# Two-layer diffusion trunk: latent attention, mLSTM, gated recurrence and MLP

A Trainium2 kernel in Tile, and a series of changes to it. Each change is traced through the code, then its result is given.

Each of two layers modulates the normalized stream `x` into 16 split tiles `u` and projects them. It then runs a gated recurrence (`lru`), an mLSTM and latent attention, adds their outputs back through `out_proj`, and ends with an MLP. Matrix products run on TensorE, most as three passes over high and low parts, into PSUM tiles of tag `p2` (three slots) and `p1` (two slots); VectorE and ScalarE evacuate most of them into slots of the tags `u`, `z`, `lx`, `ls` and `aw`. The branches are Python generators, and `weave` always advances the one whose summed yields are smallest, which fixes the code order of the instructions. Semaphores and slots are derived from that order, so a tile that finds every slot of its tag held waits until an earlier tile has been released by its last readers.

## The inputs

The reference program's inputs, by name, type and shape:

~~~text
x: float32 [1, 512, 1024]
c: float32 [1, 1024]
ctx: float32 [1, 256, 1024]
c_ctx: float32 [1024]
w_mod: float32 [2, 1024, 6144]
b_mod: float32 [2, 6144]
w_in: float32 [2, 1024, 2000]
mla_g_q: float32 [2, 256]
mla_w_uq: float32 [2, 256, 768]
mla_g_kv: float32 [2, 128]
mla_w_ukv: float32 [2, 128, 1024]
ml_gate_bias: float32 [2, 16]
lru_conv_w: float32 [2, 4, 256]
lru_conv_b: float32 [2, 256]
lru_w_a: float32 [2, 2, 4, 64, 64]
lru_b_a: float32 [2, 2, 256]
lru_w_x: float32 [2, 2, 4, 64, 64]
lru_b_x: float32 [2, 2, 256]
lru_lam: float32 [2, 2, 256]
w_out: float32 [2, 1024, 1024]
w_ff1: float32 [2, 1024, 4096]
w_ff2: float32 [2, 4096, 1024]
final_g: float32 [1024]
~~~

## The kernel

This version passes the check below. Parts that the changes do not touch are left out, as marked.

~~~python
from contextlib import ExitStack
import numpy as np
import concourse.bass as bass
import concourse.tile as tile
from concourse import mybir
from concourse._compat import with_exitstack
F32 = mybir.dt.float32
F32R = mybir.dt.float32r
I32 = mybir.dt.int32
AF = mybir.ActivationFunctionType
OP = mybir.AluOpType
AX = mybir.AxisListType
PSUM = bass.MemoryType.PSUM
L = 2
D = 1024
NK = 8
SEQ = 512
CTX = 256
T = CTX + SEQ
NB = T // 128
NF = 32
FB = 4
EPS = 1e-6
H = 4
NOPE = 128
ROPE = 64
VD = 128
QR = 256
KVR = 128
SCALE = (NOPE + ROPE) ** -0.5
DH = 64
GRID_W = 64
NEG = -1e30
COL_CONVW, COL_CONVB, COL_BA, COL_BX, COL_LAM = 0, 8, 10, 14, 18
COL_GQ, COL_GKV, COL_GB, COL_BMOD = 22, 24, 25, 26
NCOL_L = 74
COL_FG = L * NCOL_L
COL_C = COL_FG + 8
NCOLS = COL_C + 16
CST_ID, CST_COS, CST_SIN, CST_MASK = 0, 128, 128 + SEQ, 128 + 2 * SEQ
NCST = 1408
BOTH = [(0, CTX), (CTX, T)]
LAT = [(CTX, T)]
HALVES = [(CTX, CTX + SEQ // 2), (CTX + SEQ // 2, T)]
PO = 1024 - T
@with_exitstack
def trunk_kernel(ctx, tc, ins, out, dbg=None):
    nc = tc.nc
    dma = nc.sync.dma_start
    act = nc.scalar.activation
    V = nc.vector
    mm = nc.tensor.matmul
    const = ctx.enter_context(tc.tile_pool(name="const", bufs=1))
    wp = ctx.enter_context(tc.tile_pool(name="wp", bufs=3))
    sl = ctx.enter_context(tc.tile_pool(name="sl", bufs=1))
    sp = ctx.enter_context(tc.tile_pool(name="sp", bufs=2))
    pp = ctx.enter_context(tc.tile_pool(name="pp", bufs=1, space=PSUM))
    dp = ctx.enter_context(tc.tile_pool(name="dp", bufs=1, space=bass.MemoryType.DRAM))
    gdma = nc.gpsimd.dma_start
    SLOTS = {"u": 16, "z": 16, "lx": 4, "ls": 4, "aw": 3}
    SB = 3120
    def slot(tag, name, dt=F32, shape=None):
        return view(sl.tile([128, SB // 4], dt, tag=tag, bufs=SLOTS[tag], name=name), shape)
    def view(t, shape):
        if shape is None:
            return t[:, :T]
        n = int(np.prod(shape))
        names = "abcd"[:len(shape)]
        return t[:, :n].rearrange(f"p ({' '.join(names)}) -> p {' '.join(names)}",
                                  **{c: v for c, v in zip(names[1:], shape[1:])})
    def ps2(name="p2"):
        return pp.tile([128, 1024], F32, tag="p2", bufs=3, name=name)
    def ps1(name="p1"):
        return pp.tile([128, 512], F32, tag="p1", bufs=2, name=name)
    def dump(key, ap):
        if dbg is not None and key in dbg:
            dma(dbg[key], ap)
    ident = const.tile([128, 128], F32, name="ident")
    dma(ident, ins["cst"][:, CST_ID:CST_ID + 128])
    cols = const.tile([128, NCOLS], F32, name="cols")
    dma(cols, ins["cols"])
    x = [const.tile([128, T], F32, name=f"x{k}") for k in range(NK)]
    cst = const.tile([128, NCST - 128], F32, name="cst")
    cosT, sinT = cst[:, 0:SEQ], cst[:, SEQ:2 * SEQ]
    mask = cst[:, 2 * SEQ:2 * SEQ + 256].rearrange("p (d t) -> p d t", d=2)
    ones = const.tile([128, 1], F32, name="ones")
    nc.any.memset(ones, 1.0)
    fold = const.tile([128, 2], F32, name="fold")
    V.reduce_sum(fold, ident.rearrange("p (j r) -> p r j", j=4)[:, 0:2], axis=AX.X)
    def col(l, c):
        return cols[:, l * NCOL_L + c:l * NCOL_L + c + 1]
    def run(g):
        for _ in g:
            pass
    def chain(*gens):
        for g in gens:
            yield from g
    def slow(g, f):
        for c in g:
            yield f * c
    def weave(*gens):
        at = [[0.0, i, g] for i, g in enumerate(gens)]
        while any(e[2] is not filler for e in at):
            e = min(at)
            c = next(e[2], None)
            if c is None:
                at.remove(e)
            else:
                e[0] += c
                yield c
    def split_raw(src, shape):
        raw = wp.tile(shape, F32, tag="raw", bufs=3, name="raw")
        dma(raw, src)
        hi = wp.tile(shape, F32R, tag="whi", name="whi")
        lo = wp.tile(shape, F32R, tag="wlo", name="wlo")
        nc.scalar.copy(hi, raw)
        V.tensor_tensor(lo, raw, hi.bitcast(F32), op=OP.subtract)
        return hi, lo
    def split_act(src, a, b, tag, name, shape=None, tag2=None):
        hi = slot(tag, name + "h", F32R, shape)
        lo = slot(tag2 or tag, name + "l", F32R, shape)
        h, w = (hi[:, a:b], lo[:, a:b]) if shape is None else (hi, lo)
        nc.scalar.copy(h, src)
        V.tensor_tensor(w, src, h.bitcast(F32), op=OP.subtract)
        return hi, lo
    PASSES = ((0, 0), (0, 1), (1, 0))
    def mm3(dst, w, r, first, last):
        for i, (a, b) in enumerate(PASSES):
            mm(dst, w[a], r[b], start=first and i == 0, stop=last and i == 2)
    def dense(ps, wk, rk, segs, M=128):
        n = len(wk)
        for k in range(n):
            for i, (a, b) in enumerate(PASSES):
                for t0, t1 in segs:
                    mm(ps[:M, PO + t0:PO + t1], wk[k][a], rk[k][b][:, t0:t1],
                       start=(k == 0 and i == 0), stop=(k == n - 1 and i == 2))
            yield 1e-3 * (segs[-1][1] - segs[0][0]) * 1.3
    def rsqrt(v, n):
        s = sp.tile([128, 2, 24], F32, tag="rsq", bufs=2, name="rsq")
        y, t = s[:, 0, :n], s[:, 1, :n]
        V.tensor_scalar(t.bitcast(I32), v.bitcast(I32), 1, None, op0=OP.arith_shift_right)
        V.tensor_scalar(y.bitcast(I32), t.bitcast(I32), -1.0, float(0x5F1FFFF9), op0=OP.mult, op1=OP.add)
        V.tensor_tensor(t, y, y, op=OP.mult)
        V.tensor_tensor(t, t, v, op=OP.mult)
        V.tensor_scalar(t, t, -0.703952253, 0.703952253 * 2.38924456, op0=OP.mult, op1=OP.add)
        V.tensor_tensor(y, y, t, op=OP.mult)
        V.tensor_tensor(t, y, y, op=OP.mult)
        V.tensor_tensor(t, t, v, op=OP.mult)
        V.tensor_scalar(v, t, 0.375, -1.25, op0=OP.mult, op1=OP.add)
        V.tensor_tensor(t, t, v, op=OP.mult)
        V.scalar_tensor_tensor(y, t, 1.875, y, op0=OP.add, op1=OP.mult)
        return y
    class Norm:
        def __init__(self, segs, n, name):
            self.segs, self.n, self.name = segs, n, name
            self.acc = None
        def add(self, c, segs=None):
            a, e = (segs or self.segs)[0][0], (segs or self.segs)[-1][1]
            if self.acc is None:
                self.acc, self.has = slot("z", self.name + "acc"), set()
            if a not in self.has:
                self.has.add(a)
                act(self.acc[:, a:e], c[:, a:e], AF.Square)
            else:
                sq = slot("aw", self.name + "sq")
                act(sq[:, a:e], c[:, a:e], AF.Square)
                V.tensor_tensor(self.acc[:, a:e], self.acc[:, a:e], sq[:, a:e], op=OP.add)
        def columns(self, seg, out=None):
            a, e = seg
            nb = (e - a) // 128
            ps = ps1("nps")
            for i in range(nb):
                mm(ps[:, i:i + 1], self.acc[:, a + 128 * i:a + 128 * i + 128], ones, start=True, stop=True)
            v = sp.tile([128, 24], F32, tag="rsv", bufs=2, name="rsv")
            V.tensor_scalar(v[:, :nb], ps[:, :nb], 1.0 / self.n, EPS, op0=OP.mult, op1=OP.add)
            return ps, rsqrt(v[:, :nb], nb)
        def rinv(self, seg):
            ps, y = self.columns(seg)
            for i in range((seg[1] - seg[0]) // 128):
                mm(ps[:, 128 * i:128 * i + 128], y[:, i:i + 1].to_broadcast([128, 128]), ident, start=True, stop=True)
            return ps[:, :seg[1] - seg[0]]
    cs = const.tile([128, NK, 32], F32, name="cs")
    nc.any.memset(cs, 0.0)
    act(cs[:, :, 0:2], cols[:, COL_C:COL_C + 16].rearrange("p (k r) -> p k r", r=2), AF.Silu)
    modv = [const.tile([128, 6, NK, 2], F32, name=f"mod{l}") for l in range(L)]
    def mod_vec(l, v, pace):
        ps = ps1("modp")
        for k in range(NK):
            w = wp.tile([128, D], F32, tag="raw", bufs=3, name="modw")
            dma(w, ins["w_mod"][l, k * 128:(k + 1) * 128, v * D:(v + 1) * D])
            for j in range(4):
                mm(ps[32 * j:32 * j + 32, :256], cs[:, k, :], w[:, 256 * j:256 * j + 256],
                   start=(k == 0), stop=(k == NK - 1))
            if k < NK - 1:
                yield pace
        st = sp.tile([128, 256], F32, tag="vw", bufs=2, name="modst")
        V.tensor_copy(st, ps[:, :256])
        pt = ps1("modt")
        for hh in range(2):
            nc.tensor.transpose(pt[:, 128 * hh:128 * hh + 128], st[:, 128 * hh:128 * hh + 128], ident)
        b0 = l * NCOL_L + COL_BMOD + v * NK
        for hh in range(2):
            o = modv[l][:, v].rearrange("p (j e) r -> p e j r", e=2)[:, hh]
            i0 = pt[:, 128 * hh:128 * hh + 128].rearrange("p (j r) -> p j r", j=4)[:, :, 0:2]
            i1 = cols[:, b0:b0 + NK].rearrange("p (j e) -> p e j", e=2)[:, hh].unsqueeze(2).to_broadcast([128, 4, 2])
            V.tensor_tensor(o, i0, i1, op=OP.add)
        if v in (1, 4):
            V.tensor_scalar(modv[l][:, v], modv[l][:, v], 1.0, None, op0=OP.add)
        yield pace
    def mod_load(l, v, j, tags):
        ws = []
        for i, tag in enumerate(tags):
            w = slot(tag, "modw", shape=[2, 256])
            dma(w, ins["w_mod"][l, 256 * i:256 * i + 256, v * D + 256 * j:v * D + 256 * j + 256]
                .rearrange("(k p) c -> p k c", p=128))
            ws.append(w)
        return ws
    def mod_block(l, v, j, ws):
        ps = ps1("modp")
        for k in range(NK):
            mm(ps[32 * (k % 4):32 * (k % 4) + 32, :256], cs[:, k, :], ws[k // 2][:, k % 2], start=(k < 4), stop=(k >= 4))
        st = sp.tile([128, 256], F32, tag="vw", bufs=2, name="modst")
        V.tensor_copy(st, ps[:, :256])
        pt = ps1("modt")
        b0 = l * NCOL_L + COL_BMOD + v * NK + 2 * j
        for hh in range(2):
            mm(pt[:, 2 * hh:2 * hh + 2], st[:, 128 * hh:128 * hh + 128], fold, start=True, stop=True)
        V.tensor_tensor(modv[l][:, v, 2 * j:2 * j + 2], pt[:, 0:4].rearrange("p (h r) -> p h r", r=2),
                        cols[:, b0:b0 + 2].unsqueeze(2).to_broadcast([128, 2, 2]), op=OP.add)
        if v in (1, 4):
            V.tensor_scalar(modv[l][:, v, 2 * j:2 * j + 2], modv[l][:, v, 2 * j:2 * j + 2], 1.0, None, op0=OP.add)
    def cond(seg):
        return 1 if seg[0] == 0 else 0
    def new_u():
        return [(slot("u", "uh", F32R), slot("u", "ul", F32R)) for _ in range(NK)]
    def modulated(l, v, segs, norm):
        u = new_u()
        for s in segs:
            modulate(l, v, s, norm.rinv(s), range(NK), u)
        return u
    def modulate(l, v, s, rinv, chunks, u):
        r, Q = cond(s), slice(*s)
        for k in chunks:
            xn = slot("aw", "xn")
            scale, shift = [modv[l][:, v + i, k, r:r + 1] for i in (1, 0)]
            V.scalar_tensor_tensor(xn[:, Q], x[k][:, Q], scale, rinv, op0=OP.mult, op1=OP.mult)
            hi, lo = u[k]
            act(hi[:, Q], xn[:, Q], AF.Identity, bias=shift)
            V.scalar_tensor_tensor(lo[:, Q], xn[:, Q], shift, hi[:, Q].bitcast(F32), op0=OP.add, op1=OP.subtract)
    def gated_add(l, v, m, ps, segs):
        for s in segs:
            r = cond(s)
            V.scalar_tensor_tensor(x[m][:, s[0]:s[1]], ps[:, PO + s[0]:PO + s[1]],
                                   modv[l][:, v, m, r:r + 1], x[m][:, s[0]:s[1]],
                                   op0=OP.mult, op1=OP.add)
    def wchunks(hl):
        return [(hl[0][:, k], hl[1][:, k]) for k in range(NK)]
    def out_proj(l, part, y, sweeps, norm=None):
        for segs in sweeps:
            for mp in range(NK // 2):
                w = split_raw(ins["w_outc"][l, part, mp], [128, 2, 4, 128])
                for mi in range(2):
                    m = 2 * mp + mi
                    ps = ps2("outp")
                    yield from dense(ps, [(w[0][:, mi, i], w[1][:, mi, i]) for i in range(4)], y, segs)
                    gated_add(l, 2, m, ps, segs)
                    if norm is not None:
                        norm.add(x[m], segs)
    class First:
        def __init__(self, wks, rk, Ms):
            self.wks, self.rk, self.Ms = wks, rk, Ms
            self.ps = [ps2("first") for _ in wks]
        def step(self, s, k):
            for ps, wk, M in zip(self.ps, self.wks, self.Ms):
                for i, (a, b) in enumerate(PASSES):
                    mm(ps[:M, PO + s[0]:PO + s[1]], wk[k][a][:, :M], self.rk[k][b][:, s[0]:s[1]],
                       start=(k == 0 and i == 0), stop=(k == NK - 1 and i == 2))
    def in_chunk(l, u, c, segs, got, M=128):
        w = wchunks(split_raw(ins["w_inc"][l, c], [128, NK, 128]))
        ps = ps2("inp")
        yield from dense(ps, [(a[:, :M], b[:, :M]) for a, b in w], u, segs, M)
        got(ps)
    def in_gates(l, u, z):
        z["kg"] = slot("z", "kg")
        z["spare"] = [slot("lx", "xp", shape=[SB // 4]) for _ in range(2)]
        z["xb"] = [t[:, :T + 6] for t in z["spare"]]
        for xp in z["xb"]:
            nc.any.memset(xp[:, 0:2], 0.0)
            nc.any.memset(xp[:, CTX + 2:CTX + 5], 0.0)
            nc.any.memset(xp[:, T + 5:T + 6], 0.0)
        w = [wchunks(split_raw(ins["w_inc"][l, c], [128, NK, 128])) for c in range(3)]
        first = First(w, u, [80, 128, 128])
        yield first
        act(z["kg"][:80], first.ps[0][:80, PO:], AF.Identity, bias=col(l, COL_GB)[:80])
        for xp, ps in zip(z["xb"], first.ps[1:]):
            nc.scalar.copy(xp[:, 2:2 + CTX], ps[:, PO:PO + CTX])
            nc.scalar.copy(xp[:, CTX + 5:T + 5], ps[:, PO + CTX:])
    def in_kvq(l, u, z, t0):
        z["kt"] = [slot("z", "kt", shape=[NB, 128]) for _ in range(2)]
        z["vt"] = [slot("z", "vt", shape=[NB, 2, DH + 1]) for _ in range(2)]
        for t in z["vt"]:
            nc.any.memset(t[:, :, :, DH:DH + 1], 1.0)
        for half in range(2):
            ws = [split_raw(ins["w_inkv"][l, half, i], [128, 4, 256]) for i in range(2)]
            for b in range(NB):
                ps = ps2("kvp")
                for k in range(NK):
                    w = ws[k // 4]
                    bs = slice(128 * b, 128 * b + 128)
                    mm3(ps[:, :256], (u[k][0][:, bs], u[k][1][:, bs]),
                        (w[0][:, k % 4], w[1][:, k % 4]), k == 0, k == NK - 1)
                    if k % 2:
                        yield 0.66
                for p in range(2):
                    pv = ps[:, 128 * p:128 * p + 128]
                    if half == 0:
                        nc.scalar.copy(z["kt"][p][:, b], pv)
                    else:
                        nc.scalar.copy(z["vt"][p][:, b, :, 0:DH], pv.rearrange("p (h d) -> p h d", h=2))
        z["q"] = [slot("z", "mlq") for _ in range(2)]
        for c in range(2):
            yield from in_chunk(l, u, 3 + c, BOTH if t0 == 0 else LAT,
                                lambda ps: act(z["q"][c][:, t0:], ps[:, PO + t0:], AF.Copy, scale=DH ** -0.5))
    def in_mla(l, u, z, t0):
        lat = BOTH if t0 == 0 else LAT
        z["ckv"] = slot("z", "ckv")
        def got_kv(ps):
            nc.scalar.copy(z["ckv"], ps[:, PO:])
            norm = Norm(BOTH, KVR, "ckvn")
            norm.add(z["ckv"])
            for s in BOTH:
                V.scalar_tensor_tensor(z["ckv"][:, s[0]:s[1]], z["ckv"][:, s[0]:s[1]], col(l, COL_GKV), norm.rinv(s),
                                       op0=OP.mult, op1=OP.mult)
        yield from in_chunk(l, u, 9, BOTH, got_kv)
        norm = Norm(lat, QR, "cqn")
        z["cq"] = []
        for c in range(2):
            def got(ps):
                norm.add(ps[:, PO:])
                g = col(l, COL_GQ + c)
                hi, lo = slot("z", "cqh", F32R), slot("z", "cql", F32R)
                act(hi[:, t0:], ps[:, PO + t0:], AF.Copy, scale=g)
                V.scalar_tensor_tensor(lo[:, t0:], ps[:, PO + t0:], g, hi[:, t0:].bitcast(F32),
                                       op0=OP.mult, op1=OP.subtract)
                z["cq"].append((hi, lo))
            yield from in_chunk(l, u, 10 + c, lat, got)
        qs = sp.tile([128, 2, NB], F32, tag="qsc", bufs=1, name="qsc")
        for s in lat:
            b = slice(s[0] // 128, s[1] // 128)
            _, y = norm.columns(s)
            V.tensor_scalar(qs[:, 0, b], y, SCALE, None, op0=OP.mult)
            V.tensor_scalar(qs[:, 1, b], y, -SCALE, None, op0=OP.mult)
        z["qsc"] = qs
        yield 0.5
    def in_outgates(l, u, z, t0):
        mla_keys(l, z)
        z["o"] = [slot("z", "o") for _ in range(2)]
        lat = BOTH if t0 == 0 else LAT
        for c in range(2):
            yield from in_chunk(l, u, 7 + c, lat,
                                lambda ps: act(z["o"][c][:, t0:], ps[:, PO + t0:], AF.Tanh, scale=0.5))
        for c in range(2):
            def got(ps):
                g = slot("aw", "gelu")
                act(g[:, t0:], ps[:, PO + t0:], AF.Gelu_apprx_tanh)
                V.tensor_tensor(z["gb"][c][:, t0:], z["gb"][c][:, t0:], g[:, t0:], op=OP.mult)
                dump(f"yC{c}.{l}", z["gb"][c])
            yield from in_chunk(l, u, 5 + c, lat, got)
    def lru(l, z, t0):
        wl = wp.tile([128, 2, 2, 2, 128], F32, tag="raw", bufs=3, name="lruw")
        dma(wl, ins["w_lru"][l])
        lam = cols[:, l * NCOL_L + COL_LAM:l * NCOL_L + COL_LAM + 4]
        t = sp.tile([128, 6, 4], F32, tag="lrus", bufs=1, name="lrus")
# ... lines 374 to 388 left out
        hb = sp.tile([128, 8], F32, tag="lrub", bufs=1, name="lrub")
# ... lines 390 to 451 left out
    R = 36
    def ml_gates(l, z):
# ... lines 454 to 503 left out
        P = slice(0, 4)
        V.tensor_copy(w2[P, 0:128], r[P, 0:128])
        V.tensor_tensor(c3(w2[P, 128:]), c3(r[P, 128:]), bc(m[P, 127:T - 1:128], NB - 1), op=OP.add)
        P = slice(32, 36)
# ... lines 508 to 523 left out
        wold = sp.tile([128, 2, 2, NB], F32, tag="wold", bufs=1, name="wold")
# ... lines 525 to 534 left out
        rd = dp.tile([2, 4, T], F32, name=f"r{l}")
# ... lines 536 to 539 left out
    def mlstm(l, z, t0):
        b0 = t0 // 128
        r, colt, wold = z["r"], z["colt"], z["wold"]
        def ccol(i, off, d, h, b):
            c = off + 32 * d + h
            return colt[i][:, b, c:c + 1]
# ... lines 546 to 555 left out
        C = [view(t, [2, NB, DH + 1]) for t in z["spare"][4:6]]
        for i in range(NB - 1):
            for d in range(2):
                b, nb = order[d][i], order[d][i + 1]
                vw = sp.tile([128, H, DH + 1], F32, tag="vw", bufs=2, name="vw")
# ... lines 561 to 581 left out
        B = slice(b0, NB)
        for h in range(H):
# ... lines 584 to 590 left out
            for d in range(2):
# ... lines 592 to 609 left out
                nd = sp.tile([128, NB, DH + 1], F32, tag="nd", bufs=2, name="nd")
                n3 = lambda ps, b_, e_: ps[:, 65 * b_:65 * e_].rearrange("p (b c) -> p b c", c=65)
                spans = [(b0, NB)] if first < b0 else [(a, e) for a, e in ((b0, first), (first + 1, NB)) if a < e]
                for a, e in spans:
                    V.tensor_tensor(nd[:, a:e], n3(pi, a, e),
                                    colt[1][:, a:e, 32 * d + h:32 * d + h + 1].to_broadcast([128, e - a, DH + 1]),
                                    op=OP.mult)
                    V.tensor_tensor(nd[:, a:e], nd[:, a:e], n3(pn, a, e), op=OP.add)
                if first >= b0:
                    V.tensor_copy(nd[:, first], pn[:, 65 * first:65 * first + 65])
                yield 1.2
                den = sp.tile([128, NB, 1], F32, tag="den", bufs=2, name="den")
# ... lines 622 to 624 left out
                V.reciprocal(den[:, B], den[:, B])
                rb = den[:, B].to_broadcast([128, nbl, DH])
                if d == 0:
                    V.tensor_tensor(hsum[p][:, B, j], nd[:, B, 0:DH], rb, op=OP.mult)
                else:
                    V.tensor_tensor(nd[:, B, 0:DH], nd[:, B, 0:DH], rb, op=OP.mult)
                    V.tensor_tensor(hsum[p][:, B, j], hsum[p][:, B, j], nd[:, B, 0:DH], op=OP.add)
                yield 0.8
        ms = sp.tile([128, 1, NB, H], F32, tag="hms", bufs=1, name="hms")
        for p in range(2):
            sq = slot("aw", "hsq", shape=[NB, 2, DH])
            act(sq[:, B], hsum[p][:, B], AF.Square)
            V.reduce_sum(ms[:, 0, B, 2 * p:2 * p + 2], sq[:, B], axis=AX.X)
        V.tensor_scalar(ms[:, 0, B], ms[:, 0, B], 4.0 / DH, 4.0 * EPS, op0=OP.mult, op1=OP.add)
        ri = rsqrt(ms[:, 0, B].rearrange("p b h -> p (b h)"), nbl * H).rearrange("p (b h) -> p b h", h=H)
        yield 1.5
        for h in range(H):
            p, j = h // 2, h % 2
            V.tensor_tensor(hsum[p][:, B, j], hsum[p][:, B, j],
                            ri[:, :, h:h + 1].to_broadcast([128, nbl, DH]), op=OP.mult)
            yield 0.4
        for c in range(2):
            pt = ps2("hT")
            for b in range(b0, NB):
                nc.tensor.transpose(pt[:, PO + 128 * b:PO + 128 * b + 128],
                                    hsum[c][:, b].rearrange("p h d -> p (h d)"), ident)
            V.scalar_tensor_tensor(z["o"][c][:, t0:], z["o"][c][:, t0:], 1.0, pt[:, PO + t0:], op0=OP.add, op1=OP.mult)
            dump(f"yB{c}.{l}", z["o"][c])
            yield 1.3
    def wsl(w, a):
        return w[0][:, a:a + 128], w[1][:, a:a + 128]
    def mla_keys(l, z):
        kr, sw = [view(t, None) for t in z["spare"][6:8]]
        kg = z["kg"]
        for g in range(2):
            gdma(kr[64 * g:64 * g + 64], kg[0:64])
        for g in range(4):
            gdma(sw[32 * g:32 * g + 32, CTX:], kg[32 * (1 - g % 2):32 * (1 - g % 2) + 32, CTX:])
        z["krsw"] = kr, sw
    def mla_queries(l, z, t0):
        lat = BOTH if t0 == 0 else LAT
        wr = split_raw(ins["w_uqr"][l], [128, 1024])
        wn = split_raw(ins["w_uqn"][l], [128, 1024])
        wuk = split_raw(ins["w_uk"][l], [128, 512])
        z["qr"], z["qk"], qn = [], [], {}
        def rotary(p):
            x0, x1 = ps2("qrp"), ps2("qrp")
            yield from dense(x0, [wsl(wr, 256 * c + 128 * p) for c in range(2)], z["cq"], lat)
            yield from dense(x1, [wsl(wr, 512 + 256 * c + 128 * p) for c in range(2)], z["cq"], LAT)
            xr, sw = slot("aw", "xr"), slot("aw", "sw")
            if t0 == 0:
                nc.scalar.copy(xr[:, :CTX], x0[:, PO:PO + CTX])
            V.tensor_tensor(sw[:, CTX:], x1[:, PO + CTX:], sinT, op=OP.mult)
            V.tensor_tensor(xr[:, CTX:], x0[:, PO + CTX:], cosT, op=OP.mult)
            V.tensor_tensor(xr[:, CTX:], xr[:, CTX:], sw[:, CTX:], op=OP.add)
            for j in range(2):
                a, b = slice(64 * j, 64 * j + 64), slice(64 - 64 * j, 128 - 64 * j)
                t = slot("u", "qr", F32R)
                nc.scalar.copy(t[a, t0:], xr[a, t0:])
                V.tensor_tensor(t[b, t0:], xr[a, t0:], t[a, t0:].bitcast(F32), op=OP.subtract)
                z["qr"].append(t)
        def nope(h):
            ps = ps2("qnp")
            yield from dense(ps, [wsl(wn, 512 * c + 128 * h) for c in range(2)], z["cq"], lat)
            qn[h] = split_act(ps[:, PO + t0:], t0, T, "u", "qn")
        def latent(h):
            ps = ps2("qkp")
            yield from dense(ps, [wsl(wuk, 128 * h)], [qn.pop(h)], lat)
            z["qk"].append(split_act(ps[:, PO + t0:], t0, T, "uuzz"[h], "qk"))
        def tokens():
            pt = ps2("ckvT")
            for b in range(NB):
                nc.tensor.transpose(pt[:, PO + 128 * b:PO + 128 * b + 128], z["ckv"][:, 128 * b:128 * b + 128], ident)
            z["ckvT"] = split_act(pt[:, PO:], 0, T, "u", "ckvT")
            z["ckvn"] = split_act(z["ckv"], 0, T, "u", "ckv")
            yield 1.0
        def keys():
            kr, sw = z["krsw"]
            V.tensor_tensor(sw[:, CTX:], sw[:, CTX:], sinT, op=OP.mult)
            V.tensor_tensor(kr[:, CTX:], kr[:, CTX:], cosT, op=OP.mult)
            V.tensor_tensor(kr[:, CTX:], kr[:, CTX:], sw[:, CTX:], op=OP.add)
            z["kr"] = split_act(kr, 0, T, "z", "krhl")
            dump(f"kr.{l}", kr)
            yield 1.0
        yield from chain(nope(0), rotary(0), latent(0), nope(1), tokens(), rotary(1), latent(1), nope(2), keys(),
                         nope(3), latent(2), latent(3))
    def attention(l, z, t0):
        lat = BOTH if t0 == 0 else LAT
        ckv, ckvT, kr = z["ckvn"], z["ckvT"], z["kr"]
        raw = wp.tile([128, 512], F32, tag="raw", bufs=3, name="raw")
# ... lines 715 to 717 left out
        def scores(b):
            h, hp, qs, nkey = b["h"], b["hp"], b["qs"], b["nkey"]
            qb = qs.start // 128
            ks = [sg for sg in BOTH if sg[1] <= nkey]
            S = ps2("S")
            for i, (wa, ra) in enumerate(PASSES):
                for a, e in ks:
                    mm(S[:, PO + a:PO + e], z["qk"][h][wa][:, qs], ckv[ra][:, a:e], start=(i == 0), stop=False)
            for a, e in ks:
                mm(S[:, PO + a:PO + e], z["qr"][h][:, qs], kr[0][:, a:e], start=False, stop=False)
            for a, e in ks:
                mm(S[:, PO + a:PO + e], z["qr"][h][hp, qs], kr[1][hp, a:e], start=False, stop=True)
            Sv = S[:, PO:PO + nkey]
            mx = sp.tile([128, 4], F32, tag="mx", bufs=4, name="mx")
            V.reduce_max(mx[:, 0:1], Sv, axis=AX.X)
            V.tensor_tensor(mx[:, 1:2], mx[:, 0:1], z["qsc"][:, 1, qb:qb + 1], op=OP.mult)
            pr = slot("aw", "pr")
            act(pr[:, :nkey], Sv, AF.Exp, scale=z["qsc"][:, 0, qb:qb + 1], bias=mx[:, 1:2], accum_out=mx[:, 2:3])
            V.reciprocal(mx[:, 3:4], mx[:, 2:3])
            V.tensor_scalar(pr[:, :nkey], pr[:, :nkey], mx[:, 3:4], None, op0=OP.mult)
            b["pr"] = pr
        def transpose(b):
            nkb, qi, pr = b["nkey"] // 128, b["qi"], b["pr"]
            if qi == 0:
                b["g"]["pT"] = [(slot("lx", "pTh", F32R, [3, 256]), slot("ls", "pTl", F32R, [3, 256]))
                                for _ in range((nkb + 2) // 3)]
            pt = ps2("pT")
            for k in range(nkb):
                nc.tensor.transpose(pt[:, PO + 128 * k:PO + 128 * k + 128], pr[:, 128 * k:128 * k + 128], ident)
            ptv = pt[:, PO:PO + 128 * nkb].rearrange("p (b q) -> p b q", q=128)
            for i, (th, tl) in enumerate(b["g"]["pT"]):
                n = min(3, nkb - 3 * i)
                oh = th[:, :n, 128 * qi:128 * qi + 128]
                nc.scalar.copy(oh, ptv[:, 3 * i:3 * i + n])
                V.tensor_tensor(tl[:, :n, 128 * qi:128 * qi + 128], ptv[:, 3 * i:3 * i + n], oh.bitcast(F32),
                                op=OP.subtract)
        def values(b):
            g, nkb, hd = b["g"], b["nkey"] // 128, b["head"]
            if "ol" not in hd:
                hd["ol"] = (slot("u", "olh", F32R), slot("u", "oll", F32R))
            ol, g0 = hd["ol"], g["g0"]
# ... lines 759 to 764 left out
            if b["last"]:
                ps = ps2("yA")
                run(dense(ps, [wsl(wuv, VD * b["h"])], [ol], lat))
                z["yA"].append(split_act(ps[:, PO + t0:], t0, T, "zuuz"[b["h"]], "yA"))
        blocks = []
        for h in range(H):
            head = {}
            for s0, s1 in lat:
                for g0 in range(s0, s1, 256):
                    g = {"g0": g0}
                    for qi in range(2):
                        q0 = g0 + 128 * qi
                        blocks.append({"h": h, "hp": slice(64 * (h % 2), 64 * (h % 2) + 64), "qs": slice(q0, q0 + 128),
                                       "nkey": CTX if s0 == 0 else T, "g": g, "qi": qi, "head": head,
                                       "last": q0 + 128 == T})
        n = len(blocks)
        for i in range(n + 2):
            if i < n:
                scores(blocks[i])
                yield 2.0 * blocks[i]["nkey"] / T
            if 0 <= i - 1 < n:
                transpose(blocks[i - 1])
                yield 1.2 * blocks[i - 1]["nkey"] / T
            if 0 <= i - 2 < n and blocks[i - 2]["qi"] == 1:
                values(blocks[i - 2])
                yield 1.9 * blocks[i - 2]["nkey"] / T + blocks[i - 2]["last"]
    def mlp(l, segs, sweeps, u, norm):
        t0 = segs[0][0]
        flat = [s for sw in sweeps for s in sw]
        def act2(f, ps):
            t = slot("aw", "hrelu")
            act(t[:, t0:], ps[:, PO + t0:], AF.Relu)
            act(t[:, t0:], t[:, t0:], AF.Square)
            hi = slot("z", "hh", F32R)
            lo = slot("lx" if f % 2 else "ls", "hl", F32R)
            V.tensor_copy(hi[:, t0:], t[:, t0:])
            V.tensor_tensor(lo[:, t0:], t[:, t0:], hi[:, t0:].bitcast(F32), op=OP.subtract)
            return hi, lo
        def ff1(f):
            hs = []
            if f == 0:
                first = First([wchunks(split_raw(ins["w_ff1c"][l, i], [128, NK, 128])) for i in range(3)], u, [128] * 3)
                for s in flat:
                    for k in range(NK):
                        first.step(s, k)
                hs = [act2(f, ps) for ps in first.ps]
            for i in range(len(hs), FB):
                w = wchunks(split_raw(ins["w_ff1c"][l, f * FB + i], [128, NK, 128]))
                ps = ps2("ff1")
                yield from dense(ps, w, u, segs)
                hs.append(act2(f, ps))
            h[f] = hs
        def ff2(f):
            for sg in sweeps if f == NF // FB - 1 else [segs]:
                for mp in range(NK // 2):
                    w = split_raw(ins["w_ff2c"][l, f, mp], [128, 2, FB, 128])
                    for mi in range(2):
                        m = 2 * mp + mi
                        ps = ps2("ff2")
                        yield from dense(ps, [(w[0][:, mi, i], w[1][:, mi, i]) for i in range(FB)], h[f], sg)
                        gated_add(l, 5, m, ps, sg)
                        if f == NF // FB - 1:
                            norm.add(x[m], sg)
        h = {}
        yield from ff1(0)
        for f in range(1, NF // FB):
            yield from ff1(f)
            yield from ff2(f - 1)
            del h[f - 1]
        yield from ff2(NF // FB - 1)
    tags = iter(["z"] * 13 + ["ls"] * 4 + ["lx"] * 2 + ["z"] * 13)
    mod_loads = lambda j: [mod_load(0, v, j, [next(tags) for _ in range(4)]) for v in range(2)]
    modw = {0: mod_loads(0)}
    norm = Norm(BOTH, D, "n1")
    for k in range(NK):
        dma(x[k][:, :CTX], ins["ctxT"][:, k])
        dma(x[k][:, CTX:], ins["xT"][:, k])
        norm.add(x[k])
    modw[1] = mod_loads(1)
    filler = None
    for l in range(L):
        last = l == L - 1
        segs = LAT if last else BOTH
        sweeps = [[s] for s in (HALVES if last else BOTH)]
        t0 = segs[0][0]
        z = {}
        if l == 0:
            rinv = slot("z", "rinv")
            for s in BOTH:
                nc.scalar.copy(rinv[:, s[0]:s[1]], norm.rinv(s))
            u = new_u()
            mod_blocks = lambda j: [mod_block(0, v, j, modw[j][v]) for v in range(2)]
            mod_blocks(0)
            g = in_gates(l, u, z)
            first = next(g)
            for j in range(4):
                for s in BOTH:
                    modulate(l, 0, s, rinv[:, s[0]:s[1]], (2 * j, 2 * j + 1), u)
                if j < 2:
                    modw[j + 2] = mod_loads(j + 2)
                if j < 3:
                    mod_blocks(j + 1)
                for k in (2 * j, 2 * j + 1):
                    for s in BOTH:
                        first.step(s, k)
            dma(cst, ins["cst"][:, 128:])
        else:
            u = modulated(l, 0, BOTH, norm)
            g = in_gates(l, u, z)
            first = next(g)
            for s in BOTH:
                for k in range(NK):
                    first.step(s, k)
        run(g)
        filler = chain(*[mod_vec(0, v, 2.2) for v in range(2, 5)]) if l == 0 else None
        side = [filler] if filler else []
        run(weave(in_kvq(l, u, z, t0), ml_gates(l, z), lru(l, z, t0), *side))
        run(chain(*side))
        run(weave(chain(in_mla(l, u, z, t0), in_outgates(l, u, z, t0), mla_queries(l, z, t0)),
                  mlstm(l, z, t0)))
        def ybc():
            y = [split_act(t[:, t0:], t0, T, tg, "yBC") for t, tg in zip(z["o"] + z["gb"], "zzzz")]
            yield from out_proj(l, 1, y, [segs])
        run(weave(attention(l, z, t0), slow(ybc(), 3.0)))
        norm = Norm(segs, D, "n2")
        run(out_proj(l, 0, z["yA"], sweeps, norm))
        dump(f"xmid{l}", x[0])
        u = modulated(l, 3, [s for sw in sweeps for s in sw], norm)
        norm = Norm(segs, D, "n1")
        filler = chain(mod_vec(0, 5, 3.0), *[mod_vec(1, v, 8.0) for v in range(6)]) if l == 0 else None
        side = [filler] if filler else []
        run(weave(mlp(l, segs, sweeps, u, norm), *side))
        run(chain(*side))
        dump(f"xend{l}", x[0])
    for s in HALVES:
        rinv = norm.rinv(s)
        for k in range(NK):
            o = slot("aw", "o")
            V.scalar_tensor_tensor(o[:, s[0]:s[1]], x[k][:, s[0]:s[1]], cols[:, COL_FG + k:COL_FG + k + 1],
                                   rinv, op0=OP.mult, op1=OP.mult)
            dma(out[:, k, s[0] - CTX:s[1] - CTX], o[:, s[0]:s[1]])
def _layout(i):
    f = np.float32
    A = np.ascontiguousarray
    a = {}
    a["xT"] = A(i["x"][0].T.reshape(NK, 128, SEQ).transpose(1, 0, 2))
    a["ctxT"] = A(i["ctx"][0].T.reshape(NK, 128, CTX).transpose(1, 0, 2))
    a["w_mod"] = A(i["w_mod"])
    w = i["w_in"]
    cq, ckv, kr = w[:, :, :256], w[:, :, 256:384], w[:, :, 384:448]
    mq, mk, mv, mo, mg = (w[:, :, 448:704], w[:, :, 704:960], w[:, :, 960:1216], w[:, :, 1216:1472],
                          w[:, :, 1472:1488])
    xb, gb = w[:, :, 1488:1744], w[:, :, 1744:2000]
    pad = np.zeros((L, D, 48), f)
    g = np.concatenate([kr, mg, pad, xb, mq, gb, mo, ckv, cq], axis=2)
    a["w_inc"] = A(g.reshape(L, NK, 128, 12, 128).transpose(0, 3, 2, 1, 4))
    kv = np.stack([mk, mv], axis=1)
    a["w_inkv"] = A(kv.reshape(L, 2, 2, 4, 128, 256).transpose(0, 1, 2, 4, 3, 5))
    a["w_outc"] = A(i["w_out"].reshape(L, 2, 4, 128, NK // 2, 2, 128).transpose(0, 1, 4, 3, 5, 2, 6))
    a["w_ff1c"] = A(i["w_ff1"].reshape(L, NK, 128, NF, 128).transpose(0, 3, 2, 1, 4))
    a["w_ff2c"] = A(i["w_ff2"].reshape(L, NF // FB, FB, 128, NK // 2, 2, 128).transpose(0, 1, 4, 3, 5, 2, 6))
    uq = i["mla_w_uq"].reshape(L, 2, 128, H, NOPE + ROPE)
    rows = lambda w: w.reshape(L, 2, 128, -1).transpose(0, 2, 1, 3).reshape(L, 128, -1)
    a["w_uqn"] = A(rows(uq[..., :NOPE]))
    ukv = i["mla_w_ukv"].reshape(L, KVR, H, NOPE + VD)
    ukT = ukv[..., :NOPE].transpose(0, 3, 2, 1).reshape(L, NOPE, H * KVR)
    a["w_uk"] = A(ukT)
    ur = uq[..., NOPE:]
    us = np.concatenate([ur[..., ROPE // 2:], ur[..., :ROPE // 2]], axis=-1)
    a["w_uqr"] = A(np.concatenate([rows(ur), rows(us)], axis=-1))
    a["w_uv"] = A(ukv[..., NOPE:]).reshape(L, KVR, H * VD)
    wl = np.zeros((L, 128, 2, 2, 2, 128), f)
    for gi, nm in enumerate(("lru_w_a", "lru_w_x")):
        for d in range(2):
# ... lines 939 to 941 left out
    a["w_lru"] = wl
    c = np.zeros((128, NCOLS), f)
    for l in range(L):
        o = l * NCOL_L
        c[:, o + COL_CONVW:o + COL_CONVW + 8] = i["lru_conv_w"][l].reshape(4, 2, 128).transpose(2, 1, 0).reshape(128, 8)
        c[:, o + COL_CONVB:o + COL_CONVB + 2] = i["lru_conv_b"][l].reshape(2, 128).T
        for nm, cc in (("lru_b_a", COL_BA), ("lru_b_x", COL_BX), ("lru_lam", COL_LAM)):
            c[:, o + cc:o + cc + 4] = i[nm][l].reshape(4, 128).T
        c[:, o + COL_GQ:o + COL_GQ + 2] = i["mla_g_q"][l].reshape(2, 128).T
        c[:, o + COL_GKV] = i["mla_g_kv"][l]
        c[64:80, o + COL_GB] = i["ml_gate_bias"][l]
        c[:, o + COL_BMOD:o + COL_BMOD + 48] = i["b_mod"][l].reshape(48, 128).T
    c[:, COL_FG:COL_FG + 8] = i["final_g"].reshape(8, 128).T
    cc = np.stack([i["c"][0].reshape(8, 128).T, i["c_ctx"].reshape(8, 128).T], axis=-1)
    c[:, COL_C:COL_C + 16] = cc.reshape(128, 16)
    a["cols"] = c
    k = np.zeros((128, NCST), f)
    k[:, CST_ID:CST_ID + 128] = np.eye(128)
    half = ROPE // 2
    fr = (1.0 / (f(10000.0) ** (np.arange(0, half, 2, dtype=f) / f(half)))).astype(f)
    t = np.arange(SEQ)
    ang = np.concatenate([(t // GRID_W).astype(f)[:, None] * fr, (t % GRID_W).astype(f)[:, None] * fr], axis=1)
    co, si = np.cos(ang).astype(f).T, np.sin(ang).astype(f).T
    k[:, CST_COS:CST_COS + SEQ] = np.tile(co, (4, 1))
    k[:, CST_SIN:CST_SIN + SEQ] = np.concatenate([-si, si, -si, si], axis=0)
    s = np.arange(128)
    k[:, CST_MASK:CST_MASK + 128] = np.where(s[:, None] > s[None, :], NEG, 0)
    k[:, CST_MASK + 128:CST_MASK + 256] = np.where(s[:, None] < s[None, :], NEG, 0)
    a["cst"] = k
    return a
def kernel(**inputs):
    import concourse.bacc as bacc
    from concourse.bass_utils import run_bass_kernel_spmd
    arrays = _layout({k: np.asarray(v) for k, v in inputs.items()})
    nc = bacc.Bacc("TRN2", target_bir_lowering=False, num_devices=1)
    aps = {k: nc.dram_tensor(f"in_{k}", v.shape, mybir.dt.from_np(v.dtype), kind="ExternalInput").ap()
           for k, v in arrays.items()}
    out = nc.dram_tensor("out_T", (128, NK, SEQ), F32, kind="ExternalOutput").ap()
    with tile.TileContext(nc) as tc:
        trunk_kernel(tc, aps, out)
    r = run_bass_kernel_spmd(nc, [{f"in_{k}": v for k, v in arrays.items()}], core_ids=[0])
    o = np.asarray(r.results[0]["out_T"])
    return np.ascontiguousarray(o.transpose(1, 0, 2).reshape(D, SEQ).T)[None]
~~~

## The check

Each version is built for the chip and then run in the instruction-level simulator with its race detector on. The run must end, and the outputs must be finite and agree with the reference within bounds. A version can fail by a data race (a PSUM bank conflict among them), a semaphore race, a deadlock, NaN or inf, wrong values, a read of memory that it has not written, or a refusal by the build. The simulator fills memory that was never written with NaN and refuses most reads of bytes that still belong to an earlier tile. Tile gives a tile its slot at its first write; tiles of one tag take their slots in the order in which the code first writes them, while other ready work may be reordered; a deadlock over slots is found when the kernel is built.

## Change 1, to the kernel above

~~~diff
--- before.py
+++ after.py
@@ -95,6 +95,9 @@
     def chain(*gens):
         for g in gens:
             yield from g
+    def until(cond):
+        while not cond():
+            yield 0.3
     def slow(g, f):
         for c in g:
             yield f * c
@@ -651,6 +654,7 @@
             V.scalar_tensor_tensor(z["o"][c][:, t0:], z["o"][c][:, t0:], 1.0, pt[:, PO + t0:], op0=OP.add, op1=OP.mult)
             dump(f"yB{c}.{l}", z["o"][c])
             yield 1.3
+        z["spare"].clear()
     def wsl(w, a):
         return w[0][:, a:a + 128], w[1][:, a:a + 128]
     def mla_keys(l, z):
@@ -782,6 +786,7 @@
             if i < n:
                 scores(blocks[i])
                 yield 2.0 * blocks[i]["nkey"] / T
+            yield from until(lambda: not z["spare"])
             if 0 <= i - 1 < n:
                 transpose(blocks[i - 1])
                 yield 1.2 * blocks[i - 1]["nkey"] / T
@@ -834,7 +839,9 @@
         yield from ff2(NF // FB - 1)
     tags = iter(["z"] * 13 + ["ls"] * 4 + ["lx"] * 2 + ["z"] * 13)
     mod_loads = lambda j: [mod_load(0, v, j, [next(tags) for _ in range(4)]) for v in range(2)]
+    mod_blocks = lambda j: [mod_block(0, v, j, modw[j][v]) for v in range(2)]
     modw = {0: mod_loads(0)}
+    mod_blocks(0)
     norm = Norm(BOTH, D, "n1")
     for k in range(NK):
         dma(x[k][:, :CTX], ins["ctxT"][:, k])
@@ -853,8 +860,6 @@
             for s in BOTH:
                 nc.scalar.copy(rinv[:, s[0]:s[1]], norm.rinv(s))
             u = new_u()
-            mod_blocks = lambda j: [mod_block(0, v, j, modw[j][v]) for v in range(2)]
-            mod_blocks(0)
             g = in_gates(l, u, z)
             first = next(g)
             for j in range(4):
@@ -880,12 +885,11 @@
         side = [filler] if filler else []
         run(weave(in_kvq(l, u, z, t0), ml_gates(l, z), lru(l, z, t0), *side))
         run(chain(*side))
-        run(weave(chain(in_mla(l, u, z, t0), in_outgates(l, u, z, t0), mla_queries(l, z, t0)),
-                  mlstm(l, z, t0)))
         def ybc():
             y = [split_act(t[:, t0:], t0, T, tg, "yBC") for t, tg in zip(z["o"] + z["gb"], "zzzz")]
             yield from out_proj(l, 1, y, [segs])
-        run(weave(attention(l, z, t0), slow(ybc(), 3.0)))
+        run(weave(chain(in_mla(l, u, z, t0), in_outgates(l, u, z, t0), mla_queries(l, z, t0), attention(l, z, t0)),
+                  chain(mlstm(l, z, t0), until(lambda: "yA" in z), slow(ybc(), 3.0))))
         norm = Norm(segs, D, "n2")
         run(out_proj(l, 0, z["yA"], sweeps, norm))
         dump(f"xmid{l}", x[0])
~~~

The change runs `mlstm` and `ybc` in one `weave` beside the chain from `in_mla` through `attention`, with `until` gates on `z["spare"]` and `"yA"`, and moves `mod_blocks(0)` ahead of the input loads. Two things are to be checked: whether every use of the `z["spare"]` tiles precedes the first `pTh` and `pTl` writes in code order, and whether each `until` condition becomes true while its `weave` partner advances.

`lru` and `ml_gates` run in an earlier `run(weave(...))` that is exhausted before this one. Here `mla_keys` takes `z["spare"][6:8]`. It stands above the line that sets `z["o"]`, and `mlstm` reads `z["o"]` before it reaches `z["spare"].clear()`, so the two views are taken before the list is emptied. Their last reader is `keys()` in `mla_queries`, which `chain` exhausts before `attention`. `mlstm` holds `[4:6]` as `C` and clears after its last `yield 1.3`. `transpose`, which writes `pTh` and `pTl`, stands behind `until(lambda: not z["spare"])`, so all these uses come first.

`until` yields 0.3 per turn, so its clock grows and `min(at)` turns to the partner. `mlstm` contains no `until`, so it reaches `clear()` and the first condition holds. While that gate is closed one `scores` call has been traced: its `S` has its last reader in `Exp`, and its `pr` keeps one of three `aw` slots, so slots stay for the `hsq` and `hT` of `mlstm`.

The second gate comes after that clear. `values` appends to `z["yA"]` at head 0's last block, so the key exists by then, and the only wait put into `attention` is the one on `z["spare"]`. Neither gate waits for the other, and both generators run to their end.

Verdict: it passes the check.

Result: the version passed the check.

## Change 2, to the kernel above

~~~diff
--- before.py
+++ after.py
@@ -834,7 +834,9 @@
         yield from ff2(NF // FB - 1)
     tags = iter(["z"] * 13 + ["ls"] * 4 + ["lx"] * 2 + ["z"] * 13)
     mod_loads = lambda j: [mod_load(0, v, j, [next(tags) for _ in range(4)]) for v in range(2)]
+    mod_blocks = lambda j: [mod_block(0, v, j, modw[j][v]) for v in range(2)]
     modw = {0: mod_loads(0)}
+    mod_blocks(0)
     norm = Norm(BOTH, D, "n1")
     for k in range(NK):
         dma(x[k][:, :CTX], ins["ctxT"][:, k])
@@ -885,7 +887,8 @@
         def ybc():
             y = [split_act(t[:, t0:], t0, T, tg, "yBC") for t, tg in zip(z["o"] + z["gb"], "zzzz")]
             yield from out_proj(l, 1, y, [segs])
-        run(weave(attention(l, z, t0), slow(ybc(), 3.0)))
+        run(weave(chain(in_mla(l, u, z, t0), in_outgates(l, u, z, t0), mla_queries(l, z, t0), attention(l, z, t0)),
+                  chain(mlstm(l, z, t0), slow(ybc(), 3.0))))
         norm = Norm(segs, D, "n2")
         run(out_proj(l, 0, z["yA"], sweeps, norm))
         dump(f"xmid{l}", x[0])
~~~

The change adds an early `mod_blocks(0)` while keeping the later definition and call, and puts `in_mla`, `in_outgates`, `mla_queries` and `mlstm` into the `attention` weave while keeping the earlier weave of them. Two things are to be checked: whether a second `mod_blocks(0)` leaves `modv` with the same values, and whether a second pass over `u`, `z["gb"]` and `z["spare"]` finds live tiles and leaves correct results.

`mod_block` reads `modw[0]`, `cs`, `fold` and `cols`, which do not change between the calls. Its `tensor_tensor` overwrites `modv[l][:, v, 2 * j:2 * j + 2]` and only then is 1.0 added, so the second call stores the same values.

`new_u` makes 8 pairs, 16 tiles, and `SLOTS` gives "u" 16 slots. The kept `run(weave(...))` traces a whole first pass, and the new `in_mla` and `in_outgates` then read the same 16 tiles in `dense`. None can be released before those second-pass matmuls.

In the first pass `nope(0)` wants two more "u" slots for `qn`, and 0 of 16 are free. `latent(0)` needs `qn` for the first write of its `qkp`, a `p2` tile. The second pass's `inp` tiles are `p2` too and come after `qkp` in first-write order. So `qn` waits for `u`, `u` for the second `inp`, `inp` for `qkp`, and `qkp` for `qn`. The circle is closed while the kernel is built. On "z" too, `kg` cannot be released before the second `mla_keys` reads it, and the first pass's `o` tiles need slots of that tag. The second pass would also multiply `z["gb"]` by its gelu again, but wrong values need a run, which is never reached.

Verdict: it deadlocks.

Result: the version deadlocked.

~~~text
DeadlockException: Deadlock detected!
Tile o_2002 (needed by I-2115, InstActivation from kernel.py::361) is waiting for a slot of tag 'z' of pool 'sl' (bufs=16); all of that tag's slots are held by ckv_1505, colt_981, colt_982, cqh_1829, cqh_1951, cql_1830, cql_1952, gb_737, gb_738, kg_288, kt_657, kt_658, mlq_1315, mlq_1316, vt_659, vt_660.
Tile whi_2679 (needed by I-2681, InstTensorCopy from kernel.py::116) is waiting for a slot of tag 'whi' (without tag= or offset=, a tile's tag is its name) of pool 'wp' (bufs=3); all of that tag's slots are held by whi_2446, whi_2452, whi_2458.
Tile raw_3175 (needed by I-3176, InstDMACopy from kernel.py::113) is waiting for a slot of tag 'raw' (without tag= or offset=, a tile's tag is its name) of pool 'wp' (bufs=3); all of that tag's slots are held by raw_2677, raw_2885, raw_3004.
[cut]
~~~

## Change 3, on top of change 1

This one passes the check and is taken as given; later changes start from it.

~~~diff
--- before.py
+++ after.py
@@ -786,7 +786,6 @@
             if i < n:
                 scores(blocks[i])
                 yield 2.0 * blocks[i]["nkey"] / T
-            yield from until(lambda: not z["spare"])
             if 0 <= i - 1 < n:
                 transpose(blocks[i - 1])
                 yield 1.2 * blocks[i - 1]["nkey"] / T
~~~

## Change 4, on top of change 3

~~~diff
--- before.py
+++ after.py
@@ -786,6 +786,8 @@
             if i < n:
                 scores(blocks[i])
                 yield 2.0 * blocks[i]["nkey"] / T
+            while z["spare"]:
+                yield 0.3
             if 0 <= i - 1 < n:
                 transpose(blocks[i - 1])
                 yield 1.2 * blocks[i - 1]["nkey"] / T
~~~

The change adds to `attention` an inline loop that yields 0.3 while `z["spare"]` is non-empty, placed between `scores` and `transpose`. Two things are to be checked: whether `weave` advances `mlstm` to `z["spare"].clear()` while `attention` stays in the loop, and whether every access to the `lx` and `ls` tiles behind `z["spare"]` precedes the first `pTh` and `pTl` writes in code order.

`attention` yields 0.3 on each turn of the loop, `weave` adds it to that generator's clock, and `min(at)` takes the smaller clock. The other generator, `chain(mlstm(l, z, t0), ...)`, is therefore advanced between turns. In the kernel `mlstm` is exhausted before `attention` is created, so it waits for nothing there. After its last `yield 1.3` it runs `z["spare"].clear()`, and the gate on `"yA"` comes only behind that. Meanwhile one `scores` call has been traced: `S` has its last reader in that call's `Exp`, and `pr` keeps one of three `aw` slots, which leaves slots for `hsq`.

`in_gates`, `lru` and `ml_gates` belong to code that `run` has finished before this weave. `mla_keys` stores `z["spare"][6:8]` as `z["krsw"]`, and `keys()` in `mla_queries` reads them last; `chain` exhausts `mla_queries` before `attention`. `C`, from `z["spare"][4:6]`, is used inside `mlstm`, ahead of the clear. `transpose` is called after the loop has seen the empty list, so the first `pTh` and `pTl` writes stand behind every one of these accesses.

Verdict: it passes the check.

Result: the version passed the check.
